# A change to a kernel

A Trainium2 kernel in Tile for eight cores. Each change is traced through the code before it is run; then its result is given, and at the end why.

## The inputs

From the reference program:

~~~python
D_MODEL = 2048
BATCH = 1
SEQ = 512
DEPTH = 1
N_MIXERS = 2
GRID_W = 64
N_HEADS = 16
HEAD_DIM = D_MODEL // N_HEADS
WIN_H_MAX = 8
WIN_W = 16
CONV_WIDTH = 31
D_FF = 4 * D_MODEL
N_CONV_LAYERS = (DEPTH + N_MIXERS - 1) // N_MIXERS
N_NA_LAYERS = DEPTH // N_MIXERS
NORM_EPS = 1e-5
kernel_name = "hybrid_conformer_natten_encoder"
_drawn_inputs = setup_float32
def setup_float32(seed: int = 0) -> dict:
    key = jax.random.key(0)
    ks = jax.random.split(key, 24)
    def nrm(k, shape, scale):
        return jax.random.normal(k, shape, jnp.float32) * scale
    d = D_MODEL
    return {
        "x": nrm(ks[0], (BATCH, SEQ, d), 1.0),
        "norm_mix_g": 1.0 + nrm(ks[1], (DEPTH, d), 0.02),
        "norm_ffn_g": 1.0 + nrm(ks[2], (DEPTH, d), 0.02),
        "final_norm_g": 1.0 + nrm(ks[3], (d,), 0.02),
        "conv_w_pw1": nrm(ks[4], (N_CONV_LAYERS, d, 2 * d), d ** -0.5),
        "conv_b_pw1": nrm(ks[5], (N_CONV_LAYERS, 2 * d), 0.02),
        "conv_w_dw": nrm(ks[6], (N_CONV_LAYERS, CONV_WIDTH, d), CONV_WIDTH ** -0.5),
        "conv_b_dw": nrm(ks[7], (N_CONV_LAYERS, d), 0.02),
        "conv_ln_g": 1.0 + nrm(ks[8], (N_CONV_LAYERS, d), 0.02),
        "conv_ln_b": nrm(ks[9], (N_CONV_LAYERS, d), 0.02),
        "conv_w_pw2": nrm(ks[10], (N_CONV_LAYERS, d, d), d ** -0.5),
        "conv_b_pw2": nrm(ks[11], (N_CONV_LAYERS, d), 0.02),
        "na_w_qkv": nrm(ks[12], (N_NA_LAYERS, d, 3 * d), d ** -0.5),
        "na_b_qkv": nrm(ks[13], (N_NA_LAYERS, 3 * d), 0.02),
        "na_rpb": nrm(ks[14], (N_NA_LAYERS, N_HEADS, 2 * WIN_H_MAX - 1, 2 * WIN_W - 1), 0.1),
        "na_w_o": nrm(ks[15], (N_NA_LAYERS, d, d), d ** -0.5),
        "na_b_o": nrm(ks[16], (N_NA_LAYERS, d), 0.02),
        "ffn_w_up": nrm(ks[17], (DEPTH, d, D_FF), d ** -0.5),
        "ffn_w_down": nrm(ks[18], (DEPTH, D_FF, d), D_FF ** -0.5),
    }
def setup_float32(seed=0):
    import zlib
    import numpy as np
    out = dict(_drawn_inputs(seed))
    spreads = {}
    factors = {'norm_mix_g': 4.394,
     'norm_ffn_g': 3.32,
     'final_norm_g': 8.683,
     'conv_b_pw1': 4.394,
     'conv_ln_g': 4.199,
     'conv_ln_b': 4.88,
     'conv_b_pw2': 3.203,
     'conv_b_dw': 7.13}
    for name, (base, spread) in spreads.items():
        noise = np.random.default_rng([zlib.crc32(name.encode()), seed]).standard_normal(out[name].shape)
        drawn = base * np.exp(spread * noise) if base else spread * noise
        out[name] = __import__('jax').numpy.asarray(drawn.astype(out[name].dtype))
    for name, factor in factors.items():
        out[name] = (out[name] * factor).astype(out[name].dtype)
    return out
def setup_inputs():
    return {k: jnp.asarray(v).astype(jnp.bfloat16) for k, v in setup_float32(0).items()}
~~~

## The kernel

This version passes the check below.

~~~python
from contextlib import ExitStack
import concourse.bass as bass
from concourse import masks, mybir
BF = mybir.dt.bfloat16
F32 = mybir.dt.float32
I32 = mybir.dt.int32
ALU = mybir.AluOpType
ACT = mybir.ActivationFunctionType
ENG = mybir.EngineType
AX = mybir.AxisListType
R8 = ("core_a", "core_b", "hbm")
G8 = [list(range(8))]
T, D, FF = 512, 2048, 8192
EPS = 1e-5
MAGIC = float(0x5F3759DF)
AO, AN = (0, 224), (224, 288)
LO, NT = (0, 208), (208, 304)
SBLK = ((0, 80), (0, 128, 176))
def input_shard_spec():
    return {
        "x": (None, None, R8),
        "norm_mix_g": (None, R8),
        "conv_w_dw": (None, None, R8),
        "conv_b_dw": (None, R8),
        "conv_ln_g": (None, R8),
        "conv_ln_b": (None, R8),
        "conv_w_pw2": (None, None, R8),
        "conv_b_pw2": (None, R8),
        "norm_ffn_g": (None, R8),
        "final_norm_g": (R8,),
        "ffn_w_up": (None, None, R8),
        "ffn_w_down": (None, None, R8),
    }
def kernel(tc, ins, outs):
    nc = tc.nc
    V, S, P, TE, SP = nc.vector, nc.scalar, nc.gpsimd, nc.tensor, nc.sync
    out = outs[0][0]
    x = ins["x"][0]
    sync_dep = mybir.DependencyInfo(mybir.DependencyClass.Sync, mybir.DependencyReason.DATA)
    def gate(dma, inst):
        tc.add_manual_dep(dma.ins, inst.ins.name, sync_dep, reason="paces a weights load")
    def rsqrt(pool, v, n, tag, scale=1.0, bias=0.0):
        hx = pool.tile([128, n], F32, name=f"hx_{tag}")
        y = pool.tile([128, n], F32, name=f"y_{tag}")
        t = pool.tile([128, n], F32, name=f"t_{tag}")
        if scale == 1.0 and bias == 0.0:
            z = v
        else:
            zt = pool.tile([128, n], F32, name=f"z_{tag}")
            z = zt[:]
            V.tensor_scalar(out=z, in0=v, scalar1=scale, scalar2=bias, op0=ALU.mult, op1=ALU.add)
        V.tensor_scalar(out=y[:].bitcast(I32), in0=z.bitcast(I32), scalar1=-0.5, scalar2=MAGIC, op0=ALU.mult, op1=ALU.add)
        V.tensor_scalar(out=hx[:], in0=v, scalar1=0.5 * scale, scalar2=0.5 * bias, op0=ALU.mult, op1=ALU.add)
        for _ in range(2):
            if n == 1:
                V.tensor_scalar(out=t[:], in0=y[:], scalar1=y[:, 0:1], scalar2=hx[:, 0:1], op0=ALU.mult, op1=ALU.mult)
            else:
                V.tensor_tensor(out=t[:], in0=y[:], in1=y[:], op=ALU.mult)
                V.tensor_tensor(out=t[:], in0=t[:], in1=hx[:], op=ALU.mult)
            V.scalar_tensor_tensor(out=y[:], in0=t[:], scalar=1.5, in1=y[:], op0=ALU.subtract, op1=ALU.mult)
        return y
    es = ExitStack()
    with es:
        per = es.enter_context(tc.sbuf_pool(name="per", bufs=1))
        wk = es.enter_context(tc.sbuf_pool(name="wk", bufs=2))
        psm = es.enter_context(tc.psum_pool(name="psm", bufs=4))
        pst = es.enter_context(tc.psum_pool(name="pst", bufs=2))
        psc = es.enter_context(tc.psum_pool(name="psc", bufs=2))
        up = [per.tile([128, 16, 256], BF, name=f"up{j}") for j in range(4)]
        dn = [per.tile([128, 8, 2, 256], BF, name=f"dn{j}") for j in range(4)]
        h_all = [[per.tile([128, 8, NT[h]], BF, name=f"ha{h}{c}") for c in range(2)] for h in range(2)]
        ss_all = per.tile([128, 8, 4], F32, name="ssa")
        hnat = per.tile([128, 4, 256], BF, name="hnat")
        r2sq = per.tile([128, 4], F32, name="r2sq")
        gfin = per.tile([128, 256], BF, name="gfin")
        ident = per.tile([128, 128], BF, name="ident")
        s_all = [None, [per.tile([128, 8, NT[1]], BF, name=f"sa1{c}") for c in range(2)]]
        st_all = [per.tile([128, 8, 2, 2 * len(SBLK[h])], F32, name=f"sta{h}") for h in range(2)]
        pw2 = per.tile([128, 16, 256], BF, name="pw2")
        xTr = per.tile([128, 2, 512], BF, name="xTr")
        xTbg = per.tile([128, 2, 512], BF, name="xTbg")
        hb = per.tile([128, 2, 512], BF, name="hb")
        identf = per.tile([128, 128], F32, name="identf")
        ones1 = per.tile([128, 1], BF, name="ones1")
        prm = per.tile([128, 12], F32, name="prm")
        bg5 = per.tile([128, 2], F32, name="bg5")
        bpg = per.tile([128, 2], F32, name="bpg")
        y = [per.tile([128, 2, NT[h]], BF, name=f"y{h}") for h in range(2)]
        sq = [per.tile([128, 2, NT[h]], BF, name=f"sq{h}") for h in range(2)]
        early = tc.sbuf_pool(name="early", bufs=1)
        ep = early.__enter__()
        s_all[0] = [ep.tile([128, 8, NT[0]], BF, name=f"sa0{c}") for c in range(2)]
        xs = [ep.tile([128, 2, 256], BF, name=f"xs{h}") for h in range(2)]
        xT = [[ep.tile([128, 8, AN[h]], BF, name=f"xT{h}{c}") for c in range(2)] for h in range(2)]
        xg = [ep.tile([128, 512], BF, name=f"xg{c}") for c in range(2)]
        ssx_all = ep.tile([128, 8, 4], F32, name="ssxa")
        rB = ep.tile([128, 512], F32, name="rB")
        w1 = [ep.tile([128, 8, 2, 256], BF, name=f"w1_{c}") for c in range(2)]
        MD = [ep.tile([128, 2, 36, 32], BF, name=f"MD{c}") for c in range(4)]
        U = ep.tile([128, 2, 4, 136], BF, name="U")
        onesr = ep.tile([128, 96], BF, name="onesr")
        wz = hb[:].rearrange("p m t -> p (m t)")[:, 0:512]
        grow = ep.tile([2, 128], BF, name="grow")
        prows = ep.tile([12, 128], BF, name="prows")
        wrow = ep.tile([62, 4, 32], BF, name="wrow")
        bd_row = ep.tile([1, 8, 32], BF, name="bd_row")
        bd2 = ep.tile([128, 8, 4, 32], BF, name="bd2")
        gm = ep.tile([128, 2], F32, name="gm")
        man = tc.manual_schedule(engines={ENG.PE, ENG.DVE, ENG.Activation, ENG.SP, ENG.Pool})
        man.__enter__()
        S.dma_start(out=grow[:], in_=ins["norm_mix_g"][0].rearrange("(c f) -> c f", f=128))
        for h in range(2):
            SP.dma_start(out=xs[h][:], in_=x[256 * h:256 * h + 256, :].rearrange("(b p) d -> p b d", p=128))
        pid = SP.partition_id()
        c0 = pid * 256
        masks.make_identity(nc, ident[:])
        wdv = ins["conv_w_dw"][0].rearrange("t (c j f) -> (t c) j f", c=2, j=4)
        def load_param(e, i):
            nm = ("conv_ln_g", "conv_ln_b", "conv_b_pw2", "norm_ffn_g")[i]
            e.dma_start(out=prows[4 + 2 * i:6 + 2 * i, :], in_=ins[nm][0].rearrange("(c f) -> c f", f=128))
        V.memset(wz, 0.0)
        warm = wk.tile([128, 1], F32, name="warm")
        V.memset(warm[:], 0.0)
        S.activation(warm[:], warm[:], ACT.Silu)
        load_param(S, 3)
        load_param(S, 2)
        S.dma_start(out=bd_row[:], in_=ins["conv_b_dw"].rearrange("o (c f) -> o c f", f=32))
        V.memset(U[:], 0.0)
        Tt = ep.tile([128, 2, 4, 36], BF, name="Tt")
        V.memset(Tt[:], 0.0)
        V.memset(ones1[:], 1.0)
        P.memset(bd2[:], 0.0)
        V.memset(onesr[:], 1.0)
        i32 = ep.tile([128, 32], BF, name="i32")
        for q in range(4):
            V.tensor_copy(i32[32 * q:32 * q + 32, :], ident[32 * q:32 * q + 32, 32 * q:32 * q + 32])
        V.tensor_copy(identf[:], ident[:])
        w1v = ins["conv_w_pw1"][0].rearrange("(r c p) (g n) -> p c r g n", c=2, p=128, g=2)
        def load_w1(c, rr, g, after=None):
            d = SP.dma_start(out=w1[c][:, 4 * rr:4 * rr + 4, g, :], in_=w1v[:, c, 4 * rr:4 * rr + 4, g, bass.ds(c0, 256)])
            if after is not None:
                gate(d, after)
        load_w1(0, 0, 1)
        b1 = ins["conv_b_pw1"][0].rearrange("(g n) -> g n", g=2)
        for g in range(2):
            SP.dma_start(out=prows[2 * g:2 * g + 2, :], in_=b1[g, bass.ds(c0, 256)].rearrange("(c f) -> c f", f=128))
        pw2v = ins["conv_w_pw2"][0].rearrange("(k p) n -> p k n", p=128)
        upv = ins["ffn_w_up"][0].rearrange("(k p) n -> p k n", p=128)
        dnv = ins["ffn_w_down"][0].rearrange("(r m p) n -> p r m n", p=128, m=8)
        pieces = []
        for q in range(4):
            ks = slice(4 * q, 4 * q + 4)
            pieces.append((pw2[:, ks, :], pw2v[:, ks, :]))
        for j in range(4):
            for q in range(4):
                ks = slice(4 * q, 4 * q + 4)
                pieces.append((up[j][:, ks, :], upv[:, ks, 256 * j:256 * j + 256]))
        for j in range(4):
            for m in range(2):
                for q in range(2):
                    rs = slice(4 * q, 4 * q + 4)
                    pieces.append((dn[j][:, rs, m, :], dnv[:, rs, 2 * j + m, :]))
        pieces.append((gfin[:], ins["final_norm_g"][:].unsqueeze(0).to_broadcast([128, 256])))
        def feed(after, n=1):
            for _ in range(min(n, len(pieces))):
                o, i = pieces.pop(0)
                gate(SP.dma_start(out=o, in_=i), after)
        pace = {"on": False, "cols": 0}
        def tick(inst, n):
            if pace["on"]:
                pace["cols"] += n
                if pace["cols"] >= 1500:
                    pace["cols"] = 0
                    feed(inst)
        b_a, b_g, ln_g, ln_b, b_p2, g_f = (prm[:, 2 * a:2 * a + 2] for a in range(6))
        def warm_pe(n):
            for _ in range(n):
                wp = psc.tile([128, 512], F32, name="bc")
                TE.matmul(wp[:], wz[:, 0:128], wz, start=True, stop=True)
        def mix_gain():
            pp = pst.tile([128, 2], BF, name="tr")
            TE.transpose(pp[:], grow[:], ident[0:2, 0:2])
            V.tensor_copy(gm[:], pp[:])
        def params():
            pp = pst.tile([128, 12], BF, name="tr")
            TE.transpose(pp[:], prows[:], ident[0:12, 0:12])
            S.copy(prm[:], pp[:])
            S.activation(bg5[:], pp[:, 2:4], ACT.Copy, scale=0.5)
        def taps():
            pw = psc.tile([32, 4, 62], F32, name="bc")
            for j in range(4):
                TE.matmul(pw[:, j, :], wrow[:, j, :], ident[0:62, 0:62], start=True, stop=True)
            for q in range(4):
                o = Tt[32 * q:32 * q + 32, :, :, 4 - q:35 - q].rearrange("p c j t -> p j t c")
                i = pw[:].rearrange("p j (t c) -> p j t c", c=2)
                V.tensor_scalar(out=o, in0=i, scalar1=0.5, scalar2=None, op0=ALU.mult)
            S.copy(bd2[0:1, :, :, :], bd_row[:].unsqueeze(2).to_broadcast([1, 8, 4, 32]))
        def tap_matrix(cj, e):
            c, j = cj // 2, 2 * (cj % 2)
            e.tensor_tensor(
                out=MD[cj][:], in0=i32[:].unsqueeze(1).unsqueeze(1).to_broadcast([128, 2, 36, 32]),
                in1=Tt[:, c, j:j + 2, :].unsqueeze(3).to_broadcast([128, 2, 36, 32]), op=ALU.mult)
        def x_half(h):
            tp = pst.tile([128, 2, 256], BF, name="tr")
            for c in range(2):
                for b in range(2):
                    TE.transpose(tp[:, c, 128 * b:128 * b + 128], xs[h][:, b, 128 * c:128 * c + 128], ident[:])
            return tp
        def x_half_out(h, tp):
            for c in range(2):
                l = V.tensor_scalar(out=xg[c][:, 256 * h:256 * h + 256], in0=tp[:, c, :], scalar1=gm[:, c:c + 1], scalar2=None, op0=ALU.mult)
                first = l if c == 0 else first
            S.copy(xTr[:, :, 256 * h:256 * h + 256], tp[:])
            return first
        def send(cc, sem, dst, src):
            inc = cc.remote_dma_broadcast_einops(dst, src, remote_sem=sem, repeat="R p f -> S p R f")
            cc.wait_inc(sem, inc, acquire=[dst])
        def x_stats(h):
            for b in range(2):
                scr = wk.tile([128, 256], BF, name="scr2", bufs=1)
                S.activation(scr[:], xs[h][:, b, :], ACT.Square, accum_out=ssx[:, 2 * h + b:2 * h + b + 1])
        def x_scale():
            v = wk.tile([128, 4], F32, name="xv")
            V.tensor_reduce(out=v[:], in_=ssx_all[:].rearrange("p r s -> p s r"), axis=AX.X, op=ALU.add)
            return rsqrt(wk, v[:], 4, "x", 1.0 / D, EPS)
        def x_scale_rows(r):
            bt = psc.tile([128, 512], F32, name="bc")
            for b in range(4):
                TE.transpose(bt[:, 128 * b:128 * b + 128], r[:, b:b + 1].to_broadcast([128, 128]), identf[:])
            S.copy(rB[:], bt[:])
        def proj_mm(a, h, g, co, c, first, last, rr=None):
            ps = a[2 * co + 1 - g]
            for r in (range(8) if rr is None else range(4 * rr, 4 * rr + 4)):
                l = TE.matmul(ps[:], w1[c][:, r, g, co * 128:co * 128 + 128], xT[h][c][:, r, :],
                              start=(first and r == 0), stop=(last and r == 7))
                tick(l, AN[h])
        def glu_gate(gp, h, co):
            tg = wk.tile([128, AN[h]], F32, name="tg")
            V.tensor_tensor(out=tg[:], in0=gp[:], in1=rB[:, AO[h]:AO[h] + AN[h]], op=ALU.mult)
            S.activation(tg[:], tg[:], ACT.Tanh, bias=bg5[:, co:co + 1], scale=0.5)
            return tg
        def glu_out(ap, h, co, th):
            ar = wk.tile([128, AN[h]], F32, name="ar")
            V.tensor_tensor(out=ar[:], in0=ap[:], in1=rB[:, AO[h]:AO[h] + AN[h]], op=ALU.mult)
            V.tensor_scalar(out=ar[:], in0=ar[:], scalar1=b_a[:, co:co + 1], scalar2=None, op0=ALU.add)
            n = AN[h] // 4
            un = wk.tile([128, 4, n], BF, name="un")
            V.scalar_tensor_tensor(out=un[:].rearrange("p q i -> p i q"), in0=th[:].rearrange("p (i q) -> p i q", q=4), scalar=1.0,
                                   in1=ar[:].rearrange("p (i q) -> p i q", q=4), op0=ALU.add, op1=ALU.mult)
            i0 = 4 + AO[h] // 4
            for j in range(4):
                for q in range(4):
                    o = U[32 * q:32 * q + 32, co, j, i0:i0 + n]
                    i = un[32 * j:32 * j + 32, q, :]
                    if q < 2:
                        V.tensor_copy(o, i)
                    else:
                        S.copy(o, i)
        def conv_mm(h, c):
            n = NT[h] // 4
            cv = [psm.tile([128, 2, n], F32, name="mm") for _ in range(2)]
            for j in range(4):
                TE.matmul(cv[j % 2][:, j // 2, :], bd2[:, 4 * c + j, :, :], onesr[:, 0:n], start=True, stop=False)
                for d in range(9):
                    o = LO[h] // 4 + d
                    last = TE.matmul(cv[j % 2][:, j // 2, :], MD[2 * c + j // 2][:, j % 2, 4 * d:4 * d + 4, :], U[:, c, j, o:o + n],
                                     start=False, stop=(d == 8))
                    tick(last, n)
            return cv
        def conv_out(h, c, cv):
            n = NT[h] // 4
            for j in range(4):
                js = slice(32 * j, 32 * j + 32)
                for p in range(4):
                    o = y[h][js, c, p * n:p * n + n]
                    i = cv[j % 2][96 - 32 * p:128 - 32 * p, j // 2, :]
                    if j % 2 == 0:
                        V.tensor_copy(o, i)
                    else:
                        S.copy(o, i)
                if j % 2:
                    js = slice(32 * j - 32, 32 * j + 32)
                    V.tensor_tensor(out=sq[h][js, c, :], in0=y[h][js, c, :], in1=y[h][js, c, :], op=ALU.mult)
        def stats(h, cc, sem):
            nb = len(SBLK[h])
            sp_ = pst.tile([128, 2, 2 * nb], F32, name="tr")
            for c in range(2):
                for i, src in enumerate((y[h], sq[h])):
                    for b, t0 in enumerate(SBLK[h]):
                        TE.matmul(sp_[:, c, nb * i + b:nb * i + b + 1], src[:, c, t0:t0 + 128], ones1[:], start=True, stop=True)
            ss = wk.tile([128, 2, 2 * nb], F32, name=f"stl{h}")
            V.tensor_scalar(out=ss[:], in0=sp_[:], scalar1=1.0 / D, scalar2=None, op0=ALU.mult)
            inc = cc.remote_dma_broadcast_einops(st_all[h][:], ss[:], remote_sem=sem, repeat="R p c f -> S p R c f")
            cc.wait_inc(sem, inc, acquire=[st_all[h][:]])
        def ln_stats(h):
            nb = len(SBLK[h])
            e = wk.tile([128, 2 * nb], F32, name=f"lnE{h}")
            first = V.tensor_reduce(out=e[:], in_=st_all[h][:].rearrange("p r c s -> p s (r c)"), axis=AX.X, op=ALU.add)
            v = wk.tile([128, nb], F32, name=f"lnV{h}")
            V.tensor_tensor(out=v[:], in0=e[:, 0:nb], in1=e[:, 0:nb], op=ALU.mult)
            V.tensor_tensor(out=v[:], in0=e[:, nb:2 * nb], in1=v[:], op=ALU.subtract)
            V.tensor_scalar(out=v[:], in0=v[:], scalar1=0.0, scalar2=EPS, op0=ALU.max, op1=ALU.add)
            r = rsqrt(wk, v[:], nb, f"ln{h}")
            mr = wk.tile([128, nb], F32, name=f"lnM{h}")
            V.tensor_tensor(out=mr[:], in0=e[:, 0:nb], in1=r[:], op=ALU.mult)
            return r, mr
        def ln_apply(h, r, mr, cc, sems):
            bc = []
            for src in (r, mr):
                bt = psc.tile([128, NT[1]], F32, name="bc")
                for b, t0 in enumerate(SBLK[h]):
                    TE.transpose(bt[:, t0:t0 + 128], src[:, b:b + 1].to_broadcast([128, 128]), identf[:])
                bc.append(bt)
            for c in range(2):
                t1 = wk.tile([128, NT[h]], F32, name="t1")
                V.tensor_tensor(out=t1[:], in0=y[h][:, c, :], in1=bc[0][:, 0:NT[h]], op=ALU.mult)
                V.tensor_tensor(out=t1[:], in0=t1[:], in1=bc[1][:, 0:NT[h]], op=ALU.subtract)
                sl = wk.tile([128, NT[h]], BF, name="sl")
                S.activation(sl[:], t1[:], ACT.Silu, bias=ln_b[:, c:c + 1], scale=ln_g[:, c:c + 1])
                send(cc, sems[c], s_all[h][c][:], sl[:])
        def pw2_stage(h, cc, sems):
            lo, hi = LO[h], LO[h] + NT[h]
            def tok(ap):
                return ap.rearrange("d (i p) -> d p i", p=4)
            def pos(ap):
                return ap.rearrange("d (p i) -> d p i", p=4)
            ps = [psm.tile([128, NT[h]], F32, name="mm") for _ in range(2)]
            for m in range(2):
                for c in range(2):
                    for r in range(8):
                        l = TE.matmul(ps[m][:], pw2[:, 2 * r + c, 128 * m:128 * m + 128], s_all[h][c][:, r, :],
                                      start=(c == 0 and r == 0), stop=(c == 1 and r == 7))
                        tick(l, NT[h])
                hg = wk.tile([128, NT[h]], BF, name="hg")
                V.scalar_tensor_tensor(out=tok(hg[:]), in0=pos(ps[m][:]), scalar=g_f[:, m:m + 1], in1=tok(xTbg[:, m, lo:hi]),
                                       op0=ALU.mult, op1=ALU.add)
                send(cc, sems[m], h_all[h][m][:], hg[:])
            for m in range(2):
                V.scalar_tensor_tensor(out=tok(hb[:, m, lo:hi]), in0=pos(ps[m][:]), scalar=b_p2[:, m:m + 1], in1=tok(xTr[:, m, lo:hi]),
                                       op0=ALU.add, op1=ALU.add)
        def h_natural(b, ssl):
            tp = pst.tile([128, 256], BF, name="tr")
            for m in range(2):
                TE.transpose(tp[:, 128 * m:128 * m + 128], hb[:, m, 128 * b:128 * b + 128], ident[:])
            V.tensor_copy(hnat[:, b, :], tp[:])
            scr = wk.tile([128, 256], BF, name="scr2", bufs=1)
            S.activation(scr[:], tp[:], ACT.Square, accum_out=ssl[:, b:b + 1])
        def x_residual():
            V.tensor_tensor(out=bpg[:], in0=b_p2, in1=g_f, op=ALU.mult)
            for m in range(2):
                S.activation(xTbg[:, m, :], xTr[:, m, :], ACT.Identity, bias=bpg[:, m:m + 1], scale=g_f[:, m:m + 1])
        def up_mm(h, m, c, ps):
            for r in range(8):
                l = TE.matmul(ps[:], up[m // 2][:, 2 * r + c, 128 * (m % 2):128 * (m % 2) + 128], h_all[h][c][:, r, :],
                              start=(c == 0 and r == 0), stop=(c == 1 and r == 7))
            return l
        def up_out(h, ps):
            rl = wk.tile([128, NT[h]], BF, name="rl")
            S.activation(rl[:], ps[:], ACT.Relu)
            fs = wk.tile([128, NT[h]], BF, name="fs", bufs=4)
            V.tensor_tensor(out=fs[:], in0=rl[:], in1=rl[:], op=ALU.mult)
            return fs
        def up_tile(h):
            return psm.tile([128, NT[h]], F32, name="mm")
        ssx = wk.tile([128, 4], F32, name="ssx")
        with tc.collective(replica_groups=G8, sems=11, stream="a",
                           shared_outs=[t[:] for hh in xT for t in hh] + [t[:] for t in s_all[0] + h_all[0]]
                           + [t[:] for t in st_all] + [ssx_all[:]]) as cc:
            sm = cc.sems
            P.dma_start(out=wrow[:], in_=wdv)
            for i in range(2):
                load_param(P, i)
            warm_pe(5)
            mix_gain()
            x_stats(0)
            l = x_half_out(0, x_half(0))
            for rr, g in ((0, 0), (1, 1), (1, 0)):
                load_w1(0, rr, g, l)
            for rr in range(2):
                for g in (1, 0):
                    load_w1(1, rr, g)
            send(cc, sm[0], xT[0][0][:], xg[0][:, AO[0]:AO[0] + AN[0]])
            x_stats(1)
            send(cc, sm[2], ssx_all[:], ssx[:])
            send(cc, sm[1], xT[0][1][:], xg[1][:, AO[0]:AO[0] + AN[0]])
            tp1 = x_half(1)
            warm_pe(3)
            taps()
            warm_pe(4)
            tap_matrix(2, P)
            tap_matrix(0, V)
            x_half_out(1, tp1)
            send(cc, sm[3], xT[1][0][:], xg[0][:, AO[1]:AO[1] + AN[1]])
            send(cc, sm[4], xT[1][1][:], xg[1][:, AO[1]:AO[1] + AN[1]])
            tap_matrix(3, P)
            a = [psm.tile([128, AN[0]], F32, name="mm") for _ in range(4)]
            for rr in range(2):
                for g in (1, 0):
                    for co in range(2):
                        proj_mm(a, 0, g, co, 0, True, False, rr)
            r = x_scale()
            tap_matrix(1, V)
            x_scale_rows(r)
            params()
            pace["on"] = True
            for co in range(2):
                for rr in range(2):
                    for g in (1, 0):
                        proj_mm(a, 0, g, co, 1, False, True, rr)
            def proj(co, g):
                ps = psm.tile([128, AN[1]], F32, name="mm")
                proj_mm({2 * co + 1 - g: ps}, 1, g, co, 0, True, False)
                proj_mm({2 * co + 1 - g: ps}, 1, g, co, 1, False, True)
                return ps
            glu_out(a[1], 0, 0, glu_gate(a[0], 0, 0))
            cv0 = conv_mm(0, 0)
            glu_out(a[3], 0, 1, glu_gate(a[2], 0, 1))
            conv_out(0, 0, cv0)
            ga = proj(0, 1)
            cv1 = conv_mm(0, 1)
            conv_out(0, 1, cv1)
            th = glu_gate(ga, 1, 0)
            aa = psm.tile([128, AN[1]], F32, name="mm")
            proj_mm({1: aa}, 1, 0, 0, 0, True, False)
            stats(0, cc, sm[5])
            x_residual()
            proj_mm({1: aa}, 1, 0, 0, 1, False, True)
            glu_out(aa, 1, 0, th)
            r, mr = ln_stats(0)
            ga = proj(1, 1)
            ln_apply(0, r, mr, cc, sm[6:8])
            th = glu_gate(ga, 1, 1)
            pace["on"] = False
            aa = proj(1, 0)
            glu_out(aa, 1, 1, th)
            cv0 = conv_mm(1, 0)
            conv_out(1, 0, cv0)
            pace["on"] = True
            pw2_stage(0, cc, sm[8:10])
            pace["on"] = False
            cv1 = conv_mm(1, 1)
            conv_out(1, 1, cv1)
            ups = [up_tile(0), up_tile(0)]
            up_mm(0, 0, 0, ups[0])
            stats(1, cc, sm[10])
        early.__exit__(None, None, None)
        fpool = es.enter_context(tc.sbuf_pool(name="fpool", bufs=1))
        f = [fpool.tile([128, 8, 512], BF, name=f"f{m}") for m in range(8)]
        fin = [up[b][:].rearrange("p k n -> p (k n)")[:, 0:2064].bitcast(F32).rearrange("p (r f) -> p r f", r=8) for b in range(4)]
        with tc.collective(replica_groups=G8, sems=21, stream="b",
                           shared_outs=[t[:] for t in f] + [ss_all[:]]
                           + [t[:] for t in s_all[1] + h_all[1]]) as cc:
            sm = cc.sems
            def send_f(h, m, fs):
                send(cc, sm[h * 8 + m], f[m][:, :, LO[h]:LO[h] + NT[h]], fs[:])
            up_mm(0, 1, 0, ups[1])
            for m in range(8):
                if m < 2:
                    u = ups[m]
                else:
                    u = up_tile(0)
                    up_mm(0, m, 0, u)
                if m == 3:
                    ln_apply(1, r, mr, cc, sm[17:19])
                l = up_mm(0, m, 1, u)
                send_f(0, m, up_out(0, u))
                if m in (0, 1, 6, 7):
                    feed(l, 1)
                if m == 0:
                    r, mr = ln_stats(1)
                if m == 5:
                    pw2_stage(1, cc, sm[19:21])
            ssl = wk.tile([128, 4], F32, name="ssl")
            ups = [up_tile(1), up_tile(1)]
            for m in range(2):
                up_mm(1, m, 0, ups[m])
            for m in range(8):
                if m < 2:
                    u = ups[m]
                else:
                    u = up_tile(1)
                    up_mm(1, m, 0, u)
                l = up_mm(1, m, 1, u)
                send_f(1, m, up_out(1, u))
                feed(l, 1 if m < 6 else len(pieces))
                if m < 4:
                    h_natural(m, ssl)
                if m == 3:
                    send(cc, sm[16], ss_all[:], ssl[:])
            V.tensor_reduce(out=r2sq[:], in_=ss_all[:].rearrange("p r s -> p s r"), axis=AX.X, op=ALU.add)
            V.tensor_scalar(out=r2sq[:], in0=r2sq[:], scalar1=1.0 / D, scalar2=EPS, op0=ALU.mult, op1=ALU.add)
            V.reciprocal(r2sq[:], r2sq[:])
        epst = wk.tile([128, 1], F32, name="epst")
        V.memset(epst[:], EPS)
        root = wk.tile([128, 1], F32, name="root")
        S.activation(root[:], epst[:], ACT.Sqrt)
        fin3 = [up[3][:].rearrange("p k n -> p (k n)")[:, 2048 * i:2048 * i + 1024].bitcast(F32).rearrange("p (r f) -> p r f", r=8)
                for i in range(2)]
        sf3 = per.tile([128, 8, 2], F32, name="sf3")
        with tc.collective(replica_groups=G8, sems=6, stream="a", shared_outs=fin[0:3] + fin3 + [sf3[:]]) as cc:
            sm = cc.sems
            def inv_rms(ss):
                sf = wk.tile([128, 1], F32, name="sf")
                V.tensor_reduce(out=sf[:], in_=ss, axis=AX.X, op=ALU.add)
                rt = wk.tile([128, 1], F32, name="rt")
                S.activation(rt[:], sf[:], ACT.Sqrt, bias=epst[:, 0:1], scale=1.0 / D)
                rf = wk.tile([128, 1], F32, name="rf")
                V.reciprocal(rf[:], rt[:])
                return rf
            def down(ps, b, lo, hi):
                for m in range(8):
                    for r in range(8):
                        TE.matmul(ps[:], f[m][:, r, 128 * b:128 * b + 128], dn[m // 2][:, r, m % 2, lo:hi],
                                  start=(m == 0 and r == 0), stop=(m == 7 and r == 7))
            for b in range(3):
                ps = psm.tile([128, 256], F32, name="mm")
                down(ps, b, 0, 256)
                h2 = wk.tile([128, 256], F32, name="h2")
                V.scalar_tensor_tensor(out=h2[:], in0=ps[:], scalar=r2sq[:, b:b + 1], in1=hnat[:, b, :],
                                       op0=ALU.mult, op1=ALU.add)
                msg = wk.tile([128, 129], F32, name="msg")
                scr = wk.tile([128, 256], BF, name="scr2", bufs=1)
                S.activation(scr[:], h2[:], ACT.Square, accum_out=msg[:, 128:129])
                V.tensor_tensor(out=msg[:, 0:128].bitcast(BF), in0=h2[:], in1=gfin[:], op=ALU.mult)
                send(cc, sm[b], fin[b], msg[:])
                rf = inv_rms(fin[b][:, :, 128:129].rearrange("p r s -> p s r"))
                ot = pw2[:, 8 * (b % 2):8 * (b % 2) + 8, :]
                ov = out[128 * b:128 * b + 128, :].rearrange("p (r f) -> p r f", r=8)
                V.tensor_scalar(out=ot, in0=fin[b][:, :, 0:128].bitcast(BF), scalar1=rf[:, 0:1], scalar2=None, op0=ALU.mult)
                SP.dma_start(out=ov, in_=ot)
            b = 3
            sq3 = wk.tile([128, 2], F32, name="sq3")
            for hf in range(2):
                lo, hi = 128 * hf, 128 * hf + 128
                ps = psm.tile([128, 128], F32, name="mm")
                down(ps, b, lo, hi)
                h2 = wk.tile([128, 128], F32, name="h2")
                V.scalar_tensor_tensor(out=h2[:], in0=ps[:], scalar=r2sq[:, b:b + 1], in1=hnat[:, b, lo:hi],
                                       op0=ALU.mult, op1=ALU.add)
                scr = wk.tile([128, 256], BF, name="scr2", bufs=1)
                S.activation(scr[:, 0:128], h2[:], ACT.Square, accum_out=sq3[:, hf:hf + 1])
                msg = wk.tile([128, 64], F32, name="msg3")
                V.tensor_tensor(out=msg[:].bitcast(BF), in0=h2[:], in1=gfin[:, lo:hi], op=ALU.mult)
                if hf == 1:
                    send(cc, sm[5], sf3[:], sq3[:])
                send(cc, sm[3 + hf], fin3[hf], msg[:])
            rf = inv_rms(sf3[:].rearrange("p r s -> p (r s)"))
            ot = pw2[:, 8 * (b % 2):8 * (b % 2) + 8, :]
            ov = out[128 * b:128 * b + 128, :].rearrange("p (r f) -> p r f", r=8)
            V.tensor_scalar(out=ot[:, :, 0:128], in0=fin3[0].bitcast(BF), scalar1=rf[:, 0:1], scalar2=None, op0=ALU.mult)
            V.tensor_scalar(out=ot[:, 0:4, 128:256], in0=fin3[1][:, 0:4, :].bitcast(BF), scalar1=rf[:, 0:1], scalar2=None, op0=ALU.mult)
            S.activation(ot[:, 4:8, 128:256], fin3[1][:, 4:8, :].bitcast(BF), ACT.Copy, scale=rf[:, 0:1])
            SP.dma_start(out=ov[:, 0:4, :], in_=ot[:, 0:4, :])
            S.dma_start(out=ov[:, 4:8, :], in_=ot[:, 4:8, :])
        man.__exit__(None, None, None)
~~~

## The check

Each version is built for the chip and then run in the instruction-level simulator with its race detector on. The run must end, and the outputs must be finite and agree with the reference within bounds. A version can fail by a data race, a semaphore race, a deadlock, NaN or inf, wrong values, a read of memory that it has not written, or a refusal by the build. The simulator fills memory that was never written with NaN and refuses most reads of bytes that still belong to an earlier tile. Tile gives a tile its slot at its first write; tiles of one tag take their slots in the order in which the code first writes them, while other ready work may be reordered; a deadlock over slots is found when the kernel is built.

## Change 1, to the kernel above

~~~diff
--- before.py
+++ after.py
@@ -108,9 +108,9 @@
         gm = ep.tile([128, 2], F32, name="gm")
         man = tc.manual_schedule(engines={ENG.PE, ENG.DVE, ENG.Activation, ENG.SP, ENG.Pool})
         man.__enter__()
+        for h in range(2):
+            S.dma_start(out=xs[h][:], in_=x[256 * h:256 * h + 256, :].rearrange("(b p) d -> p b d", p=128))
         S.dma_start(out=grow[:], in_=ins["norm_mix_g"][0].rearrange("(c f) -> c f", f=128))
-        for h in range(2):
-            SP.dma_start(out=xs[h][:], in_=x[256 * h:256 * h + 256, :].rearrange("(b p) d -> p b d", p=128))
         pid = SP.partition_id()
         c0 = pid * 256
         masks.make_identity(nc, ident[:])
@@ -141,6 +141,7 @@
             if after is not None:
                 gate(d, after)
         load_w1(0, 0, 1)
+        load_w1(0, 0, 0)
         b1 = ins["conv_b_pw1"][0].rearrange("(g n) -> g n", g=2)
         for g in range(2):
             SP.dma_start(out=prows[2 * g:2 * g + 2, :], in_=b1[g, bass.ds(c0, 256)].rearrange("(c f) -> c f", f=128))
@@ -162,14 +163,14 @@
                     pieces.append((dn[j][:, rs, m, :], dnv[:, rs, 2 * j + m, :]))
         pieces.append((gfin[:], ins["final_norm_g"][:].unsqueeze(0).to_broadcast([128, 256])))
         def feed(after, n=1):
-            for _ in range(min(n, len(pieces))):
+            for _ in range(max(0, min(n, len(pieces)))):
                 o, i = pieces.pop(0)
                 gate(SP.dma_start(out=o, in_=i), after)
         pace = {"on": False, "cols": 0}
         def tick(inst, n):
             if pace["on"]:
                 pace["cols"] += n
-                if pace["cols"] >= 1500:
+                if pace["cols"] >= 1400:
                     pace["cols"] = 0
                     feed(inst)
         b_a, b_g, ln_g, ln_b, b_p2, g_f = (prm[:, 2 * a:2 * a + 2] for a in range(6))
@@ -326,6 +327,8 @@
                 return ap.rearrange("d (p i) -> d p i", p=4)
             ps = [psm.tile([128, NT[h]], F32, name="mm") for _ in range(2)]
             for m in range(2):
+                if m == 1:
+                    pace["on"] = False
                 for c in range(2):
                     for r in range(8):
                         l = TE.matmul(ps[m][:], pw2[:, 2 * r + c, 128 * m:128 * m + 128], s_all[h][c][:, r, :],
@@ -374,7 +377,7 @@
             mix_gain()
             x_stats(0)
             l = x_half_out(0, x_half(0))
-            for rr, g in ((0, 0), (1, 1), (1, 0)):
+            for rr, g in ((1, 1), (1, 0)):
                 load_w1(0, rr, g, l)
             for rr in range(2):
                 for g in (1, 0):
@@ -400,13 +403,14 @@
                         proj_mm(a, 0, g, co, 0, True, False, rr)
             r = x_scale()
             tap_matrix(1, V)
-            x_scale_rows(r)
-            params()
             pace["on"] = True
             for co in range(2):
                 for rr in range(2):
                     for g in (1, 0):
                         proj_mm(a, 0, g, co, 1, False, True, rr)
+                    if co == 0 and rr == 0:
+                        x_scale_rows(r)
+                        params()
             def proj(co, g):
                 ps = psm.tile([128, AN[1]], F32, name="mm")
                 proj_mm({2 * co + 1 - g: ps}, 1, g, co, 0, True, False)
@@ -417,27 +421,30 @@
             glu_out(a[3], 0, 1, glu_gate(a[2], 0, 1))
             conv_out(0, 0, cv0)
             ga = proj(0, 1)
+            pace["on"] = False
             cv1 = conv_mm(0, 1)
             conv_out(0, 1, cv1)
-            th = glu_gate(ga, 1, 0)
-            aa = psm.tile([128, AN[1]], F32, name="mm")
-            proj_mm({1: aa}, 1, 0, 0, 0, True, False)
+            th0 = glu_gate(ga, 1, 0)
+            aa0 = psm.tile([128, AN[1]], F32, name="mm")
+            proj_mm({1: aa0}, 1, 0, 0, 0, True, False)
             stats(0, cc, sm[5])
+            pace["on"] = True
             x_residual()
-            proj_mm({1: aa}, 1, 0, 0, 1, False, True)
-            glu_out(aa, 1, 0, th)
+            proj_mm({1: aa0}, 1, 0, 0, 1, False, True)
             r, mr = ln_stats(0)
             ga = proj(1, 1)
+            aa = psm.tile([128, AN[1]], F32, name="mm")
+            proj_mm({3: aa}, 1, 0, 1, 0, True, False)
             ln_apply(0, r, mr, cc, sm[6:8])
+            pace["on"] = False
+            proj_mm({3: aa}, 1, 0, 1, 1, False, True)
+            glu_out(aa0, 1, 0, th0)
             th = glu_gate(ga, 1, 1)
-            pace["on"] = False
-            aa = proj(1, 0)
             glu_out(aa, 1, 1, th)
             cv0 = conv_mm(1, 0)
             conv_out(1, 0, cv0)
             pace["on"] = True
             pw2_stage(0, cc, sm[8:10])
-            pace["on"] = False
             cv1 = conv_mm(1, 1)
             conv_out(1, 1, cv1)
             ups = [up_tile(0), up_tile(0)]
@@ -464,8 +471,10 @@
                     ln_apply(1, r, mr, cc, sm[17:19])
                 l = up_mm(0, m, 1, u)
                 send_f(0, m, up_out(0, u))
-                if m in (0, 1, 6, 7):
+                if m in (0, 1, 2, 6, 7):
                     feed(l, 1)
+                if m == 2:
+                    feed(l, len(pieces) - 17)
                 if m == 0:
                     r, mr = ln_stats(1)
                 if m == 5:
~~~

### Trace

1. Hunks in order.
   - xs loads move from the SP queue to the ScalarE queue, ahead of grow.
   - `load_w1(0, 0, 0)` becomes an early ungated load into w1[0].
   - `feed` clamps its count at 0, and the `tick` threshold goes from 1500 to 1400.
   - `pw2_stage` turns pacing off at m == 1.
   - The gated list loses (0, 0).
   - `x_scale_rows(r)` and `params()` move inside the c=1 projection loop (tags "bc", "tr"; rB, prm, bg5).
   - Pacing is off over conv_mm(0, 1), and aa becomes aa0, th becomes th0. glu_out(aa0) moves behind ln_apply, and proj(1, 0) is split around ln_apply (tags "mm", "tg", "bc").
   - One `pace["on"] = False` after pw2_stage goes.
   - Stream b feeds at m = 2 as well, plus `len(pieces) - 17`.

2. Loads. xs[h] keeps its source and shape, and its readers x_stats and x_half come later. A plain DMA from the ScalarE queue is HWDGE, which the Trainium skill's DMA page allows, and the dtype is unchanged. The w1[0] parts are now (0,1), (0,0) early and (1,1), (1,0) gated; w1[1] gets its four as before. All eight quarters are written once, before proj_mm. The early call follows the definition of `load_w1` and of c0. Closed.

3. Moved x_scale_rows and params. Who reads rB, prm or bg5 before they are written? The loop holds only proj_mm, which reads w1 and xT. The first reader is `glu_out(a[1], 0, 0, glu_gate(a[0], 0, 0))`, after the loop. The condition `co == 0 and rr == 0` is met once. r comes from x_scale, before the loop. The transposes write "bc" and "tr" banks, while a[0..3] are open in "mm" banks. Could the transposes clear bits of an open group? The Trainium skill's PSUM page limits a clear to the one 2 KiB bank of the output, and the banks differ: 4 + 2 + 2 = 8, one per slot. Closed.

4. Pacing is the real question, because a piece not fed before its reader in program order leaves unwritten bytes. The list holds 4 (pw2) + 16 (up) + 16 (dn) + 1 (gfin) = 37. up[3] is pieces 17 to 20.
   - c=1 projections: 32 matmuls of 224 columns. Seven make 1568, so 4 feeds; 4 left, 896.
   - conv_mm(0, 0): 36 matmuls of 52. Ten more reach 1416, feed 5; 26 left give 1352.
   - proj(0, 1): 16 of 288. The first makes 1640, feed 6; then 5 make 1440, so 15 give feeds 7, 8, 9; remainder 0.
   - Pacing off for conv_mm(0, 1) and the first half of aa0.
   - Second half of aa0: 8 of 288, feed 10 after five; 864 left.
   - proj(1, 1): two make 1440, feed 11; of 14, ten give feeds 12 and 13; four leave 1152.
   - aa, c=0: one makes 1440, feed 14; five more, feed 15; two leave 576.
   - Pacing off for the rest, then on for pw2_stage(0) at m = 0: 16 of 208. Four make 576 + 832 = 1408, feed 16; seven make 1456, feed 17; five left. At m = 1 pacing goes off.
   Total 17 when stream b starts.

5. Readers against that count. pw2 is pieces 1 to 4, all fed in the c=1 projections, ahead of pw2_stage(0). up[0] is 5 to 8 and up[1] is 9 to 12, fed before the first up_mm. up[2] is 13 to 16, fed. up[3] has piece 17 only, and its first reader is up_mm(0, 6, 0, u). Stream b feeds 18 at m = 0, 19 at m = 1, 20 at m = 2. Then `feed(l, len(pieces) - 17)` is feed(l, 0), as 37 - 20 = 17, and the clamp makes a negative count harmless. So up[3] is whole at m = 2, four trips before its reader. m = 6 and 7 bring 22. In the second loop m = 0 to 5 bring 28, and m = 6 feeds the remaining 9; m = 7 feeds none. dn and gfin are complete before down(). Closed by counting.

6. Does any gate make a cycle? Each `gate(SP.dma_start(...), after)` in `feed` waits for a matmul already issued, the two gated `load_w1` parts wait for `x_half_out`'s first tensor_scalar, also already issued, and no gated load writes a tile that such an instruction reads later than itself. At m = 2 the gate is the last up_mm(0, 2, 1) matmul, which reads up[1]. No cycle. Removing the second `pace["on"] = False` leaves pacing off, since the m == 1 branch has set it; conv_mm(1, 1) and pw2_stage(1) add no feed.

7. "mm" slots, four. In order of first write: a (four tiles), cv0 (5, 6), ga (7), cv1 (8, 9), aa0 (10), ga (11), aa (12), cv0 of h=1 (13, 14), pw2 pair (15, 16).
   Is there a cycle with aa0 held past ln_apply? Live at ln_apply are aa0, ga, aa: three of four, with cv1 freed by conv_out(0, 1) and the first ga freed by glu_gate(ga, 1, 0), both earlier on their engines. Even with strict rotation, 11 takes 7's slot, 12 takes 8's, 13 takes 9's and 14 takes 10's; aa0 is read by glu_out(aa0), before conv_mm(1, 0) in program order. 15 and 16 need 11 and 12, read by glu_gate(ga, 1, 1) and glu_out(aa, 1, 1). No cycle.

8. VectorE now meets ln_stats and ln_apply ahead of glu_out(aa0). ln_stats waits for stats(0), whose sum needs only y[0] and sq[0] from conv_out. ln_apply needs the PE transposes, which sit behind proj(1, 1) and the c=0 half of aa; these need w1, xT and free slots only. The second half of aa follows the transposes and waits for nothing on VectorE. Every core sends sm[5] before waiting on it, and the sends keep the order 5, 6, 7, 8, 9, 10, so the semaphore use is as before.

9. "tg" has two buffers: th0 is the third tile and th the fourth, and th is written after glu_out(aa0) has read th0. Names: glu_out(aa0, 1, 0, th0) gets co 0, glu_out(aa, 1, 1, th) gets co 1 with th from the ga of proj(1, 1). Keys: proj_mm({1: aa0}, 1, 0, 0, ...) gives 2*0+1-0 = 1; proj_mm({3: aa}, 1, 0, 1, ...) gives 3. The flags are (True, False) for c=0 then (False, True) for c=1, so start comes at r = 0 of c=0 and stop at r = 7 of c=1. aa's group stays open across ln_apply's transposes, which go to "bc" banks, so its bits survive.

10. U. glu_out(aa0) writes columns 60 to 131 of co 0. conv_mm(0, 0) reads up to 8 + 52 - 1 = 59, and conv_mm(1, 0) reads 52 to 135 after both glu_out calls. Columns 132 to 135 and 0 to 3 hold the memset zeros. Values are therefore those of the earlier order. r and mr passed to ln_apply(0) are not rebound until stream b's m = 0.

11. Weighing. No new operand kind, tile, or semaphore appears, and SBUF does not grow. The riskiest access is up_mm(0, 6, ...) reading up[3], which only just gets its last quarter through the added m = 2 feed; the count of 20 closes it. The second is aa0 held longer, closed by the three-of-four slot count. The forecast is a pass.

Verdict before the run: it passes the check (chance of passing: 91 in 100).

### Result

The version passed the check.

## Why change 1 passed

A near version read memory that it had not written, or went out of bounds:

~~~text
concourse.bass_interp.WorkerFailure: Worker process crashed during simulation: 1 (exit code 1), 3 (exit code 1), 4 (exit code 1), 7 (exit code 1), 8 (exit code 1)
Worker 1 raised RuntimeError: Attempt to read data for sbuf tensor up3_112 (id: 9) accessed memory that's uninitialized
(The other workers' errors are in this exception's `raised`, and on stderr.)
~~~

From that version to this one:

~~~diff
--- before.py
+++ after.py
@@ -164,5 +164,5 @@
         pieces.append((gfin[:], ins["final_norm_g"][:].unsqueeze(0).to_broadcast([128, 256])))
         def feed(after, n=1):
-            for _ in range(min(n, len(pieces))):
+            for _ in range(max(0, min(n, len(pieces)))):
                 o, i = pieces.pop(0)
                 gate(SP.dma_start(out=o, in_=i), after)
@@ -171,5 +171,5 @@
             if pace["on"]:
                 pace["cols"] += n
-                if pace["cols"] >= 1500:
+                if pace["cols"] >= 1400:
                     pace["cols"] = 0
                     feed(inst)
@@ -474,4 +474,6 @@
                 if m in (0, 1, 2, 6, 7):
                     feed(l, 1)
+                if m == 2:
+                    feed(l, len(pieces) - 17)
                 if m == 0:
                     r, mr = ln_stats(1)
~~~

The place where it could break is `up[3]`, pieces 17 to 20 of the weights list. Its first reader is `up_mm(0, 6, 0, u)`, and any piece fed after that call is a write the read does not wait for.

With `pace["cols"] >= 1400` the ticks feed 17 pieces: 4 in the c=1 projections, 1 in conv_mm(0, 0), 4 in proj(0, 1), 1 in the second half of aa0, 3 in proj(1, 1), 2 in the aa half and 2 in pw2_stage at m = 0. Trips m = 0, 1, 2 of stream b bring 20.

With 1500 the same places give 4, 1, 3, 1, 3, 1 and 2, which is 15, and 18 after m = 2. Pieces 19 and 20 are then missing when m = 6 reads them. The message "sbuf tensor up3_112 ... uninitialized" fits that.

`feed(l, len(pieces) - 17)` guards the same place: with 18 fed it would add 2, while here it adds 0. By count, either edit alone suffices; neither alone was run. The `max(0, ...)` clamp changes nothing, because a negative `range` is already empty. The rule comes from the message and the check: in this kernel a matmul's read of its weights must follow a write of those bytes in program order.

The trace in hindsight. The forecast was right. Steps 4 and 5 decided it: 17 paced pieces plus 3 give 20, so `up[3]` is whole before m = 6, and the later feeds (2, 6, 9) use up all 37. One reason in step 5 is false: the clamp is not what makes a negative count harmless, because `range` of a negative number is already empty without it. The count does not rest on that reason, and the other steps hold. The recount also confirms the "mm" slots in step 7 and the U columns in step 10 (60 to 131 written; reads up to 59, and 52 to 135). The pass settles in the build and the simulator the doubts over the longer-held aa0 and the open group across the transposes. It settles nothing about the chip.

To carry over. When a change narrows the windows in which a shared counter paces weight loads, or moves its threshold, count the pieces issued before each reader in program order, down to the last quarter of the tile.
